# A change to a kernel

A Trainium2 kernel in Tile. Each change is traced through the code before it is run; then its result is given, and at the end why.

## The inputs

From the reference program:

~~~python
D_MODEL = 1024
BATCH = 1
SEQ = 512
DEPTH = 1
CTX_LEN = 256
GRID_W = 64
S5_WIDTH = D_MODEL // 4
S5_CH_PER_GROUP = 16
S5_GROUPS = S5_WIDTH // S5_CH_PER_GROUP
S5_STATE = 64
CONV_HEAD_DIM = 64
CONV_WIDTH = D_MODEL - S5_WIDTH
CONV_HEADS = CONV_WIDTH // CONV_HEAD_DIM
CONV_ROW_WIDTH = CONV_WIDTH // 2
CONV_TAPS = 3
D_MIX = S5_WIDTH + CONV_WIDTH
D_IN_PROJ = S5_WIDTH + 3 * CONV_WIDTH
N_EXPERT_GROUPS = 4
EXPERTS_PER_GROUP = 4
N_EXPERTS = N_EXPERT_GROUPS * EXPERTS_PER_GROUP
TOP_K_IN_GROUP = 2
D_EXPERT = D_MODEL // 2
N_MOD = 6
RMS_EPS = 1e-6
DT_MIN = 1e-3
DT_MAX = 1e-1
kernel_name = 'hybrid_s5_shortconv_hmoe_prefix_dit'
~~~

The reference program's inputs, by name, type and shape:

~~~text
x: float32 [1, 512, 1024]
c: float32 [1, 1024]
ctx: float32 [1, 256, 1024]
c_ctx: float32 [1024]
w_mod: float32 [1, 1024, 6144]
b_mod: float32 [1, 6144]
norm1_g: float32 [1, 1024]
norm2_g: float32 [1, 1024]
w_in: float32 [1, 1024, 2560]
s5_lambda_re: float32 [1, 2, 16, 64]
s5_lambda_im: float32 [1, 2, 16, 64]
s5_log_dt: float32 [1, 2, 16]
s5_b_re: float32 [1, 2, 16, 64, 16]
s5_b_im: float32 [1, 2, 16, 64, 16]
s5_c_re: float32 [1, 2, 16, 16, 64]
s5_c_im: float32 [1, 2, 16, 16, 64]
s5_d: float32 [1, 256]
w_glu: float32 [1, 256, 256]
b_glu: float32 [1, 256]
conv_w: float32 [1, 3, 768]
w_out: float32 [1, 1024, 1024]
router_group_w: float32 [1, 1024, 4]
router_group_b: float32 [1, 4]
router_expert_w: float32 [1, 1024, 16]
router_expert_b: float32 [1, 16]
expert_w1: float32 [1, 16, 1024, 512]
expert_w3: float32 [1, 16, 1024, 512]
expert_w2: float32 [1, 16, 512, 1024]
final_g: float32 [1024]
~~~

## The kernel

This version passes the check below. Parts that the changes do not touch are left out, as marked.

~~~python
from contextlib import ExitStack
import concourse.bass as bass
import concourse.tile as tile
from concourse import mybir
from concourse._compat import with_exitstack
F32 = mybir.dt.float32
F32R = mybir.dt.float32r
BF = mybir.dt.bfloat16
I32 = mybir.dt.int32
AF = mybir.ActivationFunctionType
OP = mybir.AluOpType
KB = 256
CAP = 96
@with_exitstack
def layer_kernel(
    ctx_: ExitStack, tc, x, c, ctx, c_ctx, w_mod, b_mod, norm1_g, norm2_g, w_in, s5_lambda_re,
    s5_lambda_im, s5_log_dt, s5_b_re, s5_b_im, s5_c_re, s5_c_im, s5_d, w_glu, b_glu, conv_w, w_out,
    router_group_w, router_group_b, router_expert_w, router_expert_b, expert_w1, expert_w3,
    expert_w2, final_g, out, dbg=None,
):
    nc = tc.nc
    V, S, P, T, D = nc.vector, nc.scalar, nc.gpsimd, nc.tensor, nc.sync
    X_AXIS = mybir.AxisListType.X
    def dump(name, ap):
        if dbg is not None and name in dbg:
            D.dma_start(dbg[name], ap)
    def after(q, z, why):
        tc.add_manual_dep(q.ins, z.ins.name, mybir.DependencyInfo(mybir.DependencyClass.Sync, mybir.DependencyReason.DATA),
                          reason=why)
    def dap(t, off, dims):
        return bass.AP(tensor=t.tensor, offset=t.offset + off, ap=dims)
    AR_KB = 198
    nc.alloc_sbuf_tensor("slab", [128, AR_KB * KB], F32, side="right")
    base = nc.sbuf_top
    cst = ctx_.enter_context(tc.tile_pool(name="cst", bufs=1))
    psp = ctx_.enter_context(tc.tile_pool(name="psp", bufs=1, space=bass.MemoryType.PSUM))
    drp = ctx_.enter_context(tc.tile_pool(name="drp", bufs=1, space=bass.MemoryType.DRAM))
    made = {}
    def at(kb, shape, part=128, dt=F32):
        n = 1
        for q in shape:
            n *= q
        off = int(round(kb * 1024))
        assert off + 4 * n <= AR_KB * 1024, (kb, shape)
        key = (off, n, dt)
        if key not in made:
            made[key] = nc.alloc_sbuf_tensor_at(f"b{off}_{n}_{len(made)}", [128, n], dt, offset=base + off).ap()
        a = made[key][0:part]
        if len(shape) == 1:
            return a
        names = "abcdef"[:len(shape)]
        kw = {names[i]: shape[i] for i in range(1, len(shape))}
        return a.rearrange(f"p ({' '.join(names)}) -> p {' '.join(names)}", **kw)
    def atr(kb, shape, part=128):
        return at(kb, shape, part, F32R)
    def f32(a):
        return a.bitcast(F32)
    def split(x_, hi, lo, e=None):
        S.activation(hi, x_, AF.Copy)
        return (e or V).tensor_sub(lo, x_, f32(hi))
    bank = [psp.tile([128, 512], F32, name=f"bank{i}") for i in range(8)]
    groups = {"a": [0, 1, 2, 3], "v": [4, 7], "s": [5, 6], "c": [0, 1, 2, 3], "m": [4, 7], "w": list(range(8)),
              "e": list(range(7)), "t": [7]}
    bctr = {g: 0 for g in groups}
    def nb(g="w"):
        b = bank[groups[g][bctr[g] % len(groups[g])]]
        bctr[g] += 1
        return b
    def ct(shape, dt, name):
        return cst.tile(shape, dt, name=name)
    def mm(o, l, r, start, stop):
        T.matmul(o, l, r, start=start, stop=stop)
    def mm3(o, xh, xl, wh, wl, start, stop, w_first=False):
        for n, (a, b) in enumerate(((xh, wh), (xl, wh), (xh, wl))):
            l, r = (b, a) if w_first else (a, b)
            T.matmul(o, l, r, start=start and n == 0, stop=stop and n == 2)
    R_X = R_MIN = R_SBD = 0
    R_F, R_HC, R_FC, R_H = 16, 32, 40, 48
    R_CA, R_T, R_W, R_V, R_U, R_TMP = 64, 82, 90, 102, 114, 124
    R_CONV, R_SM = 133, 138
    R_YT = R_MINT = 147
    R_RING, R_HI, R_MOD, R_ODD = 163, 175, 187, 195
    vec = at(R_ODD, [128], part=16)
    vec2 = at(R_ODD + 0.5, [128], part=44)
    XC = [at(R_X + 4 * i, [1024]) for i in range(4)] + [at(R_HC + 4 * i, [1024]) for i in range(2)]
    wm_slot = [at(R_RING + 4 * i, [8, 128]) for i in range(8)]
    R2 = at(R_ODD + 1, [128], part=32)
    LD = ct([128, 2, 8], F32, "LD")
    Bt = at(R_SM, [2, 2, 8, 16])
    Cr = at(R_SM + 2, [2, 2, 128])
    def load_mod(q):
        m = (q // 4 % 2) * 8 + q // 8 * 4 + q % 4
        D.dma_start(wm_slot[q % 8], dap(w_mod, m * 128, [[6144, 128], [6144 * 128, 8], [1, 128]]))
    def load_x(i):
        D.dma_start(XC[i], dap(x, 2 * i * 1024, [[1024, 2], [8192, 64], [1, 1024]]))
    def load_c(i):
        D.dma_start(XC[4 + i], dap(ctx, 4 * i * 1024, [[1024, 4], [8192, 32], [1, 1024]]))
    s5_loads = []
    for ri, src in enumerate((s5_lambda_re, s5_lambda_im)):
        for d in range(2):
            r0 = (ri * 2 + d) * 8
            s5_loads.append((R2[r0:r0 + 8].rearrange("r (a p) -> r a p", a=2),
                             dap(src, d * 1024, [[64, 8], [512, 2], [1, 64]])))
    for g in range(2):
        s5_loads.append((LD[g * 64:(g + 1) * 64], dap(s5_log_dt, g * 8, [[0, 64], [16, 2], [1, 8]])))
    for ri, src in enumerate((s5_b_re, s5_b_im)):
        for d in range(2):
            for g in range(2):
                s5_loads.append((Bt[g * 64:(g + 1) * 64, ri, d],
                                 dap(src, d * 16384 + g * 8192, [[16, 64], [1024, 8], [1, 16]])))
    for ri, src in enumerate((s5_c_re, s5_c_im)):
        s5_loads.append((Cr[:, ri].rearrange("r d (a p) -> r (d a) p", a=2), dap(src, 0, [[64, 128], [8192, 4], [1, 64]])))
    s5_loads.append((vec2[0:16], dap(b_mod, 0, [[128, 16], [1, 128]])))
    s5_loads.append((vec2[16:24], dap(norm1_g, 0, [[128, 8], [1, 128]])))
    s5_loads.append((vec2[24:26], dap(b_glu, 0, [[128, 2], [1, 128]])))
    s5_loads.append((vec2[26:44], dap(conv_w, 0, [[128, 18], [1, 128]])))
    def small(n):
        for _ in range(n):
            if s5_loads:
                o_, i_ = s5_loads.pop(0)
                D.dma_start(o_, i_)
    S.dma_start(vec[0:8], dap(c, 0, [[128, 8], [1, 128]]))
    S.dma_start(vec[8:16], dap(c_ctx, 0, [[128, 8], [1, 128]]))
    load_mod(0)
    load_mod(1)
# ... lines 126 to 140 left out
    P.iota(jp, pattern=[[1, 128]], base=0, channel_multiplier=-1)
    ident = ct([128, 128], F32, "ident")
    V.tensor_scalar(ident, jp, 0.0, None, op0=OP.is_equal)
    tri = ct([128, 128], BF, "tri")
    V.tensor_scalar(tri, jp, 0.0, None, op0=OP.is_gt)
# ... lines 146 to 152 left out
    def tr(o, i, n=None):
        n = i.partition_size() if n is None else n
        T.transpose(o, i, ident[0:n, 0:n])
    def rsqrt(o, ss, t):
        n = ss.shape[-1]
        v = [t[:, i * n:(i + 1) * n] for i in range(3)]
        a = t[:, 3 * n:4 * n]
        for i in range(3):
            V.tensor_scalar(v[i], ss, 4.0 ** -i / 1024, 4.0 ** -i * 1e-6, op0=OP.mult, op1=OP.add)
        V.tensor_scalar(o.bitcast(I32), v[0].bitcast(I32), 1, None, op0=OP.logical_shift_right)
        V.tensor_scalar(o.bitcast(I32), o.bitcast(I32), -1.0, float(0x5f3759df), op0=OP.mult, op1=OP.add)
        for i in range(3):
            if n == 1:
                V.scalar_tensor_tensor(a, o, o, v[i], op0=OP.mult, op1=OP.mult)
            else:
                V.tensor_mul(a, o, o)
                V.tensor_mul(a, a, v[i])
            V.scalar_tensor_tensor(o, a, -3.0, o, op0=OP.add, op1=OP.mult)
        return V.tensor_scalar(o, o, -0.125, None, op0=OP.mult)
# ... lines 172 to 210 left out
    MAGIC = 12582912.0
# ... lines 212 to 214 left out
        V.tensor_scalar(n, xc, 1.4426950408889634, MAGIC, op0=OP.mult, op1=OP.add)
# ... lines 216 to 219 left out
        V.tensor_scalar(q, r, cs[6], None, op0=OP.mult)
        for k in range(5, -1, -1):
            V.scalar_tensor_tensor(q, q, cs[k], r, op0=OP.add, op1=OP.mult)
        V.tensor_scalar(n, n, 127.0, 0.0, op0=OP.add, op1=OP.max)
        V.tensor_scalar(xc.bitcast(I32), n, 8388608.0, None, op0=OP.mult)
        V.scalar_tensor_tensor(o, q, 1.0, xc, op0=OP.add, op1=OP.mult)
    def vsincos(so, co, th, t):
        k, r, r2, ps_, pc_, q = t
        V.tensor_scalar(k, th, 0.6366197723675814, MAGIC, op0=OP.mult, op1=OP.add)
# ... lines 229 to 234 left out
        V.scalar_tensor_tensor(ps_, ps_, 0.0, r2, op0=OP.add, op1=OP.mult)
        V.scalar_tensor_tensor(ps_, ps_, -1.6666654611e-1, r2, op0=OP.add, op1=OP.mult)
        V.scalar_tensor_tensor(ps_, ps_, 1.0, r, op0=OP.add, op1=OP.mult)
        V.tensor_scalar(pc_, r2, 2.443315711809948e-5, -1.388731625493765e-3, op0=OP.mult, op1=OP.add)
        V.scalar_tensor_tensor(pc_, pc_, 0.0, r2, op0=OP.add, op1=OP.mult)
        V.scalar_tensor_tensor(pc_, pc_, 4.166664568298827e-2, r2, op0=OP.add, op1=OP.mult)
        V.scalar_tensor_tensor(pc_, pc_, -0.5, r2, op0=OP.add, op1=OP.mult)
        V.tensor_scalar(pc_, pc_, 1.0, None, op0=OP.add)
        V.tensor_scalar(q, k, 0.25, -0.375, op0=OP.mult, op1=OP.add)
        V.tensor_scalar(q, q, MAGIC, None, op0=OP.add)
        V.tensor_scalar(q, q, -MAGIC, None, op0=OP.add)
        V.scalar_tensor_tensor(q, q, -4.0, k, op0=OP.mult, op1=OP.add)
        V.tensor_scalar(r, q, 1.0, None, op0=OP.is_equal)
        V.scalar_tensor_tensor(r2, q, 3.0, r, op0=OP.is_equal, op1=OP.add)
# ... lines 249 to 252 left out
        V.tensor_scalar(k, q, 2.0, None, op0=OP.is_ge)
        V.tensor_scalar(k, k, -2.0, 1.0, op0=OP.mult, op1=OP.add)
        V.tensor_mul(so, so, k)
        V.scalar_tensor_tensor(k, q, 2.0, r, op0=OP.is_equal, op1=OP.add)
        V.tensor_scalar(k, k, -2.0, 1.0, op0=OP.mult, op1=OP.add)
        V.tensor_mul(co, co, k)
    def cmul(e, orr, oi, ar, ai, br, bi, t1, t2):
        e.tensor_mul(t1, ar, br)
        e.tensor_mul(t2, ai, bi)
        e.tensor_sub(orr, t1, t2)
        e.tensor_mul(t1, ar, bi)
        e.tensor_mul(t2, ai, br)
        e.tensor_add(oi, t1, t2)
# ... lines 266 to 275 left out
    W = at(R_W, [2, 16, 96])
    Min = at(R_MIN, [2, 2, 8, 128])
    CA = at(R_CA, [2, 2, 8, 9, 16])
    Tz = at(R_T, [16, 128])
    last_hx = [None]
    CT = at(R_SM + 2, [2, 2, 8, 16])
# ... lines 282 to 391 left out
        P.iota(jk, pattern=[[1, 16]], base=16, channel_multiplier=-1)
        m0 = ct([32, 16], F32, "m0")
        V.tensor_scalar(kd, jk, 0.0, None, op0=OP.is_equal)
        V.tensor_scalar(m0, jk, 16.0, None, op0=OP.is_equal)
# ... lines 396 to 426 left out
    def run(g, n):
        for _ in range(n):
            if next(g, 0) == 0:
                return
# ... lines 431 to 434 left out
    def norm_rows(i):
        S.activation(junk, XC[i], AF.Square, accum_out=ss1[:, i, 0:1])
        ladder = rsqrt(ss1[:, i, 1:2], ss1[:, i, 0:1], ss1[:, i, 2:6])
        S.activation(XC[i], XC[i], AF.Copy, scale=ss1[:, i, 1:2])
    for i in range(4):
        norm_rows(i)
    F = [at(R_F + 2 * k, [8, 64]) for k in range(8)]
    L = [atr(R_F + 2 * k, [8, 64]) for k in range(8)]
    H = [atr(R_H + 2 * k, [8, 64]) for k in range(8)]
    FC = [at(R_FC + k, [8, 32]) for k in range(8)]
    LC = [atr(R_FC + k, [8, 32]) for k in range(8)]
    HC = [atr(R_HC + k, [8, 32]) for k in range(8)]
# ... lines 447 to 460 left out
    def w_piece(off, e=None):
        i = pi[0] % 3
        pi[0] += 1
        D.dma_start(raw[i], dap(w_in, off, [[2560, 128], [2560 * 128, 8], [1, 128]]))
        split(raw[i], hi[i], low[i], e)
        return hi[i], low[i]
    uT = at(R_U, [2, 8, 96])
    ud = drp.tile([256, 768], F32, name="ud")
# ... lines 469 to 499 left out
    YPOS = [0, 1, 7, 6, 5, 4, 3, 2]
    Y = [at(R_YT + 2 * YPOS[k], [512]) for k in range(8)]
# ... lines 502 to 537 left out
    U = at(R_U, [16, 160])
    def s5_scan():
# ... lines 540 to 599 left out
        for g4 in range(2):
            b = nb("s")
            for g in range(4):
                gp = g4 * 4 + g
                o = b[:, g * 128:(g + 1) * 128]
                for d in range(2):
                    for ri in range(2):
                        mm(o, Sbd[:, d, ri, gp], CA[:, d, ri, gp, 1 - d:9 - d].rearrange("p a b -> p (a b)"),
                           d == 0 and ri == 0, False)
                for gg in range(2):
                    mm(b[gg * 64:(gg + 1) * 64, g * 128:(g + 1) * 128], U[:, gg * 8 + gp, 96:160],
                       Tz[:, gg * 8 + gp], False, True)
            S.activation(ys[:, g4 * 4:g4 * 4 + 4].rearrange("p g h -> p (g h)"), b, AF.Copy)
        dump("ys", ys.rearrange("p a b -> p (a b)"))
        yield
# ... lines 615 to 624 left out
        for j4 in range(2):
            b = nb("s")
            for j in range(4):
                tr(b[:, j * 128:(j + 1) * 128], gs_[:, j4 * 4 + j].rearrange("p g h -> p (g h)"))
            S.activation(gT[:, :, j4 * 4:j4 * 4 + 4, :], b.rearrange("p (j a c) -> p a j c", j=4, a=2), AF.Copy)
        wg = at(R_TMP, [2, 256])
        D.dma_start(wg, dap(w_glu, 0, [[256, 128], [256 * 128, 2], [1, 256]]))
        sg = at(R_V + 8, [2, 512])
        for mo in range(2):
            b = nb("s")
            for ki in range(2):
                mm(b, wg[:, ki, mo * 128:(mo + 1) * 128], gT[:, ki].rearrange("p j c -> p (j c)"), ki == 0, ki == 1)
            S.activation(sg[:, mo], b, AF.Sigmoid, bias=vT[:, 40 + mo:41 + mo])
            V.tensor_mul(Y[mo], gT[:, mo].rearrange("p j c -> p (j c)"), sg[:, mo])
        yield
    acc = [at(32 + 2 * q, [512]) for q in range(8)]
    mx2, sh2, A2, mx5 = (acc[2 * i:2 * i + 2] for i in range(4))
    def mod_rows():
        mslot = [at(R_MOD + 4 * i, [2, 512]) for i in range(2)]
        mi = 0
        for q in range(8):
            P.memset(acc[q], 0.0)
            acc2 = acc[7 - q % 2] if q < 6 else acc[7]
            D.dma_start(acc[q][0:1, :], dap(b_mod, 2048 + q * 512, [[512, 1], [1, 512]]))
            for k2 in range(4):
                m = mslot[mi % 2]
                mi += 1
                D.dma_start(m, dap(w_mod, 2 * k2 * 128 * 6144 + 2048 + q * 512,
                                   [[6144, 128], [6144 * 128, 2], [1, 512]]))
                for kk in range(2):
                    k = 2 * k2 + kk
                    if kk == 0 or q == 7:
                        V.scalar_tensor_tensor(acc[q], m[:, kk], sc[:, k:k + 1], acc[q], op0=OP.mult, op1=OP.add)
                    elif k2 == 0:
                        S.activation(acc2, m[:, kk], AF.Copy, scale=sc[:, k:k + 1])
                    else:
                        S.activation(m[:, kk], m[:, kk], AF.Copy, scale=sc[:, k:k + 1])
                        P.tensor_add(acc2, acc2, m[:, kk])
                if k2 == 3 and q < 7:
                    P.tensor_add(acc[q], acc[q], acc2)
                yield
            b = nb("m")
            mm(b, ones_f, acc[q], True, True)
            if q // 2 == 2:
                g2 = at(195, [512])
                D.dma_start(g2, dap(norm2_g, (q % 2) * 512, [[0, 128], [1, 512]]))
                V.scalar_tensor_tensor(acc[q], b, 1.0, g2, op0=OP.add, op1=OP.mult)
            else:
                S.activation(acc[q], b, AF.Copy)
    td = drp.tile([640, 1024], F32, name="td")
    yd = drp.tile([640, 1024], F32, name="yd")
    tab = drp.tile([6 * CAP * 16, 4], I32, name="tab")
# ... lines 677 to 690 left out
    run(mods_, 99)
    if dbg is not None and "Y" in dbg:
        for k in range(8):
            D.dma_start(dbg["Y"][:, k * 512:(k + 1) * 512], Y[k])
    colF = ct([128, 4], F32, "colF")
    P.iota(colF, pattern=[[128, 4]], base=0, channel_multiplier=1, allow_small_or_imprecise_dtypes=True)
    eI = ct([128, 16], F32, "eI")
    P.iota(eI, pattern=[[1, 16]], base=0, channel_multiplier=0, allow_small_or_imprecise_dtypes=True)
    dec = ct([128, 4], F32, "dec")
    P.iota(dec, pattern=[[-1, 4]], base=4, channel_multiplier=0, allow_small_or_imprecise_dtypes=True)
    slotI = ct([128, CAP], F32, "slotI")
    P.iota(slotI, pattern=[[1, CAP]], base=0, channel_multiplier=0, allow_small_or_imprecise_dtypes=True)
    dumpF = ct([128, 1], F32, "dumpF")
    P.iota(dumpF, pattern=[[0, 1]], base=512, channel_multiplier=1, allow_small_or_imprecise_dtypes=True)
    tileF = ct([128, 4, 2], F32, "tileF")
    P.iota(tileF, pattern=[[1, 4], [0, 2]], base=0, channel_multiplier=0, allow_small_or_imprecise_dtypes=True)
    Dt = ct([128, 4, 2, 6], BF, "Dt")
    P.memset(Dt, 1.0)
    V.tensor_copy(Dt[:, :, :, 1], colF[:, 0:1, None].to_broadcast([128, 4, 2]))
    V.tensor_copy(Dt[:, :, :, 2], tileF)
    wr = ct([128, 8, 20], F32, "wr")
    P.dma_start(wr[:, :, 0:4], dap(router_group_w, 0, [[4, 128], [512, 8], [1, 4]]))
    P.dma_start(wr[:, :, 4:20], dap(router_expert_w, 0, [[16, 128], [2048, 8], [1, 16]]))
    rb = ct([128, 20], F32, "rb")
    P.dma_start(rb[:, 0:4], dap(router_group_b, 0, [[0, 128], [1, 4]]))
    P.dma_start(rb[:, 4:20], dap(router_expert_b, 0, [[0, 128], [1, 16]]))
    ring = [0, 4, 8, 12, 16, 20, 24, 28, 48, 52, 56, 60, 163, 167, 171, 175, 179, 183]
    ring += [147, 151, 155, 159, 64, 68, 72, 76, 108, 112] + [40, 191] + [80, 84, 88, 92]
    hps = [116, 120, 124, 128, 132, 136, 140]
    pieces = []
    w13 = [[(src[0, e, k2 * 256:(k2 + 1) * 256].rearrange("(k p) f -> p k f", p=128), [2, 512])
            for src in (expert_w1, expert_w3) for k2 in range(4)] for e in range(16)] + [[]]
    w2 = [[(expert_w2[0, e, k * 128:(k + 1) * 128], [1024]) for k in range(4)] for e in range(16)]
    AHEAD, LEAD, REST = 6, 3, 2
    pieces += w13[0] + w2[0] + w13[1][0:LEAD]
    for e in range(1, 16):
        pieces += w13[e][LEAD:8] + w13[e + 1][0:LEAD]
        if e < 14:
            pieces += w2[e]
        elif e == 14:
            pieces += w2[14][0:4 - REST]
        else:
            pieces += w2[14][4 - REST:4] + w2[15]
    n_load = [0]
    n_split = [0]
    def load_to(n):
        while n_load[0] <= min(n, len(pieces) - 1):
            src, sh = pieces[n_load[0]]
            d = D.dma_start(at(ring[n_load[0] % len(ring)], sh), src)
            loads.append(d)
            if n_load[0] >= len(ring):
                after(d, loads[n_load[0] - 6], "few loads in flight")
            n_load[0] += 1
    loads = []
    late = []
    def split_to(n):
        while n_split[0] <= min(n, len(pieces) - 1):
            m = n_split[0]
            sh = pieces[m][1]
            r = ring[m % len(ring)]
            with ExitStack() as es:
                for q in late if len(hps) <= m < 24 else []:
                    es.enter_context(tc.issue_after(q.ins))
                split(at(r, sh), atr(hps[m % len(hps)], sh), atr(r, sh), P if m == 190 or 12 <= m < 187 and m % 3 == 2 else None)
            n_split[0] += 1
    XR = [at(80 + 4 * i, [1024]) for i in range(4)]
    YL = [atr(R_YT + 2 * YPOS[k], [512]) for k in range(8)]
    YH = [atr(64 + 2 * k, [512]) for k in range(8)]
    NWO = 5
    wor = [at(96 + 4 * i, [512]) for i in range(NWO)]
    wol = [atr(96 + 4 * i, [512]) for i in range(NWO)]
    woh = [atr(98 + 4 * i, [512]) for i in range(NWO)]
    order = [2, 3, 4, 5, 6, 0, 1, 7]
    todo = [(h, k) for h in range(2) for k in order]
    psb = [[bank[4 + i] for i in range(4)], [bank[i] for i in range(4)]]
    lgb = bank[6]
    wo_last = [None]
    def wo_load(n):
        if n < 16:
            h, k = todo[n]
            wo_last[0] = D.dma_start(wor[n % NWO], w_out[0, k * 128:(k + 1) * 128, h * 512:(h + 1) * 512])
    def wo_mm(n):
        h, k = todo[n]
        i = n % NWO
        P.tensor_mul(wor[i], wor[i], mx2[h])
        split(wor[i], woh[i], wol[i])
        if h == 0:
            split(Y[k], YH[k], YL[k])
        for q in range(4):
            l = slice(q * 128, q * 128 + 128)
            mm3(psb[h][q], YH[k][:, l], YL[k][:, l], woh[i], wol[i], n % 8 == 0, n % 8 == 7)
    for n in range(NWO):
        wo_load(n)
    load_to(1)
    for i in range(4):
        D.dma_start(XR[i], dap(x, 2 * i * 1024, [[1024, 2], [8192, 64], [1, 1024]]))
    zt = at(187, [1024])
    zb = zt.bitcast(BF)
    P.memset(zt, 0.0)
    D.dma_start(yd[512:640, :], zt)
    D.dma_start(td[512:640, :], zt)
    for n in range(8):
        wo_mm(n)
        wo_load(n + NWO)
        with tc.issue_after(wo_last[0].ins):
            load_to(min(2 + n if n < 8 else 10 + 2 * (n - 8), 17))
    AST = ct([128, 2, 8], F32, "AST")
    crow = ct([128, 20], F32, "crow")
    wrA = ct([128, 8, 20], F32, "wrA")
    b = bank[3]
    for j, src in enumerate((A2, sh2)):
        for k in range(8):
            tr(b[:, j * 8 + k:j * 8 + k + 1], src[k // 4][0:1, k % 4 * 128:(k % 4 + 1) * 128])
    V.tensor_copy(AST.rearrange("p a b -> p (a b)"), b[:, 0:16])
    V.tensor_mul(wrA, wr, AST[:, 0, :, None].to_broadcast([128, 8, 20]))
    for k in range(8):
        mm(b[:, 32:52], AST[:, 1, k:k + 1].to_broadcast([128, 128]), wr[:, k], k == 0, k == 7)
    V.tensor_add(crow, b[:, 32:52], rb)
    Mb = ct([128, 4, 16], BF, "Mb")
    OF = ct([128, 4, 2, 4, 4], F32, "OF")
    RM = ct([128, 4, 16], F32, "RM")
    G12 = ct([128, 4, 2], F32, "G12")
    ss2 = ct([128, 2, 4], F32, "ss2")
    rs = ct([128, 4], F32, "rs")
    rst = ct([128, 16], F32, "rst")
    tTs = [at(187 + 2 * i, [4, 128]) for i in range(4)]
    junk2 = at(144, [256]).bitcast(BF)
    def add_x(i, h):
        r = slice(h * 512, h * 512 + 512)
        V.tensor_add(XR[i][:, r], psb[h][i], XR[i][:, r])
    lg_mm, act_copy = [None], [None]
    def logits(i, h):
        r = slice(h * 512, h * 512 + 512)
        b = bank[(4, 5, 7)[i % 3]]
        for k in range(4):
            tr(b[:, k * 128:(k + 1) * 128], XR[i][:, (h * 4 + k) * 128:(h * 4 + k + 1) * 128])
        D.dma_start(yd[i * 128:(i + 1) * 128, r], XR[i][:, r])
        S.activation(junk2, XR[i][:, r], AF.Square, accum_out=ss2[:, h, i:i + 1])
        tT = tTs[i]
        if i == 3 or h == 0:
            act_copy[0] = S.activation(tT.rearrange("p a b -> p (a b)"), b, AF.Copy)
        else:
            V.tensor_copy(tT.rearrange("p a b -> p (a b)"), b)
        for k in range(4):
            lg_mm[0] = T.matmul(lgb[:, i * 32:i * 32 + 20], tT[:, k], wrA[:, h * 4 + k], start=False, stop=h == 1 and k == 3,
                     skip_group_check=True)
    for i in range(4):
# ... lines 838 to 840 left out
        logits(i, 0)
    for n in range(8, 16):
        wo_mm(n)
        wo_load(n + NWO)
        with tc.issue_after(wo_last[0].ins):
            load_to(min(2 + n if n < 8 else 10 + 2 * (n - 8), 17))
    for i in range(4):
        add_x(i, 1)
        logits(i, 1)
    load_to(29)
    with tc.issue_after(lg_mm[0].ins):
        for _ in range(22):
            mm(bank[3][:, 0:256], ones_b, ones_f.bitcast(BF), True, True)
    V.tensor_add(ss2[:, 0], ss2[:, 0], ss2[:, 1])
    rsqrt(rs, ss2[:, 0], rst)
    for i in range(4):
        S.activation(XR[i], XR[i], AF.Copy, scale=rs[:, i:i + 1])
        D.dma_start(td[i * 128:(i + 1) * 128, :], XR[i])
    lg = ct([128, 4, 20], F32, "lg")
    V.tensor_mul(lg, lgb[:, 0:128].rearrange("p (i n) -> p i n", i=4)[:, :, 0:20], rs[:, :, None].to_broadcast([128, 4, 20]))
    V.tensor_add(lg, lg, crow[:, None, :].to_broadcast([128, 4, 20]))
    def top(val, oh, mx, w):
        sh = list(val.shape)
        bc = lambda q: q[:, :, :, None].to_broadcast(sh)
        V.reduce_max(mx, val, axis=X_AXIS)
        V.tensor_tensor(oh, val, bc(mx), op=OP.is_equal)
        V.tensor_mul(oh, oh, dec[:, None, None, :].to_broadcast(sh))
        V.reduce_max(w, oh, axis=X_AXIS)
        V.tensor_tensor(oh, oh, bc(w), op=OP.is_equal)
    gs1, gp_, dm = (ct([128, 4], F32, q) for q in ("gs1", "gp_", "dm"))
    pe, w4, m2 = (ct([128, 4, 4], F32, q) for q in ("pe", "w4", "m2"))
# ... lines 872 to 884 left out
    b = bank[7]
    mm(b[:, 0:64], tri, Mb.rearrange("p i e -> p (i e)"), True, False)
    for q in range(3):
        for i in range(q + 1, 4):
            mm(b[:, i * 16:i * 16 + 16], ones_b, Mb[:, q], False, q == 2)
    V.tensor_scalar(RM, Mb, -4096.0, 4096.0, op0=OP.mult, op1=OP.add)
    V.tensor_add(RM, RM, b[:, 0:64].rearrange("p (i e) -> p i e", i=4))
    X0 = [bank[0], bank[1]]
    gate = ct([CAP, 16], F32, "gate")
    idx = ct([CAP, 16], I32, "idx")
    OH0 = [ct([128, CAP], F32, f"OH0{i}") for i in range(4)]
    for i in range(4):
        last_oh = V.tensor_scalar(OH0[i], slotI, RM[:, i, 0:1], None, op0=OP.is_equal)
    late += [last_oh, act_copy[0]]
    for k in range(8):
        for i in range(4):
            mm(X0[k // 4][:, k % 4 * CAP:(k % 4 + 1) * CAP], XR[i][:, k * 128:(k + 1) * 128], OH0[i], i == 0, i == 3)
    groups["w"] = [2, 3, 6, 7, 4, 5, 0, 1]
    bctr["w"] = 0
    XG, YO = 187, 36
    XHs, XLs = [96, 102], [99, 105]
    sil, hh, hT_h, hT_l = 32, 34, 144, 145.5
    def gather(e):
        if e > 15:
            return
        xg = at(XG, [1024], part=CAP)
        return P.indirect_dma_start(out=xg, out_offset=None, in_=td[:, :],
                             in_offset=bass.IndirectOffsetOnAxis(ap=idx[:, e:e + 1], axis=0),
                             bounds_check=639, oob_is_err=True)
    def add_rows(src, ix):
        P.indirect_dma_start(out=yd[:, :], out_offset=bass.IndirectOffsetOnAxis(ap=ix, axis=0),
                             in_=src, in_offset=None, bounds_check=639, oob_is_err=True, compute_op=OP.add)
    st = {}
    def columns(e, h):
        if e > 15:
            return
        if e == 0:
            st["x", e, h] = X0[h]
            return
        xg = at(XG, [1024], part=CAP)
        b = st["x", e, h] = nb()
        for k in range(4):
            q = h * 4 + k
            tr(b[:, k * CAP:(k + 1) * CAP], xg[:, q * 128:(q + 1) * 128])
    def modulated(e, h):
        if e > 15:
            return
        b = st["x", e, h]
        z = at(XLs[e % 2], [8, CAP])[:, h * 4:h * 4 + 4]
        for k in range(4):
            q = h * 4 + k
            if h == 0:
                S.activation(z[:, k], b[:, k * CAP:(k + 1) * CAP], AF.Identity, scale=AST[:, 0, q:q + 1],
                             bias=AST[:, 1, q:q + 1])
            else:
                V.tensor_scalar(z[:, k], b[:, k * CAP:(k + 1) * CAP], AST[:, 0, q:q + 1], AST[:, 1, q:q + 1],
                                op0=OP.mult, op1=OP.add)
    def parts(e, h):
        if e > 15:
            return
        z = at(XLs[e % 2], [8, CAP])[:, h * 4:h * 4 + 4]
        split(z, atr(XHs[e % 2], [8, CAP])[:, h * 4:h * 4 + 4], atr(XLs[e % 2], [8, CAP])[:, h * 4:h * 4 + 4])
    n_used = [0]
    def used():
        n_used[0] += 1
        load_to(n_used[0] + len(ring) - 1)
        split_to(n_used[0] + AHEAD - 1)
    def piece(q=0):
        n = n_used[0] + q
        sh = pieces[n][1]
        return atr(hps[n % len(hps)], sh), atr(ring[n % len(ring)], sh)
    def up_(e, w, k2):
        if e > 15:
            return
        if k2 == 0:
            st["h", e, w] = nb()
        b = st["h", e, w]
        XH, XL = atr(XHs[e % 2], [8, CAP]), atr(XLs[e % 2], [8, CAP])
        wh, wl = piece()
        for kk in range(2):
            k = 2 * k2 + kk
            mm3(b[0:CAP], XH[:, k], XL[:, k], wh[:, kk], wl[:, kk], k == 0, k == 7)
    def gated(e):
        S.activation(at(sil, [512], part=CAP), st["h", e, 0][0:CAP], AF.Silu)
    def hidden(e):
        s_, h_ = at(sil, [512], part=CAP), at(hh, [512], part=CAP)
        V.tensor_mul(h_, s_, st["h", e, 1][0:CAP])
    def ht(e):
        p = (hT_h, hT_l) if e < 15 else (XHs[0], XHs[0] + 1.5)
        return [atr(q, [4, CAP]) for q in p]
    def hidden_t(e):
        h_ = at(hh, [512], part=CAP)
        b = nb()
        for k in range(4):
            tr(b[:, k * CAP:(k + 1) * CAP], h_[:, k * 128:(k + 1) * 128])
        split(b[:, 0:4 * CAP].rearrange("p (a b) -> p a b", a=4), *ht(e))
    def down(e, k, hs=(0, 1)):
        if k == 0 and hs[0] == 0:
            st["y", e] = [nb(), nb()]
        yb = st["y", e]
        hH, hL = ht(e)
        wh, wl = piece(k if len(hs) == 1 else 0)
        for h in hs:
            r = slice(h * 512, h * 512 + 512)
            mm3(yb[h][0:CAP], hH[:, k], hL[:, k], wh[:, r], wl[:, r], k == 0, k == 3)
    def rows(e, hs=(0, 1)):
        if e < 0:
            return
        yb = st["y", e]
        yt = at(YO if e < 15 else XG, [1024], part=CAP)
        for h in hs:
            r = slice(h * 512, h * 512 + 512)
            V.scalar_tensor_tensor(yt[:, r], yb[h][0:CAP], gate[:, e:e + 1], mx5[h][0:CAP], op0=OP.mult, op1=OP.mult)
        if e < 15:
            add_rows(yt, idx[:, e:e + 1])
    for h in range(2):
        columns(0, h)
        modulated(0, h)
        parts(0, h)
    with tc.issue_after(last_oh.ins):
        V.tensor_sub(pe, gl, gm.to_broadcast([128, 4, 4]))
        S.activation(pe, pe, AF.Exp)
        V.reduce_sum(gs1, pe, axis=X_AXIS)
        V.reciprocal(gp_, gs1)
        V.tensor_sub(w4, m2, m1)
        V.tensor_mul(w4, w4, ohg)
        V.reduce_sum(dm, w4, axis=X_AXIS)
        S.activation(dm, dm, AF.Exp)
        g1, g2_ = G12[:, :, 0], G12[:, :, 1]
        V.tensor_scalar(g1, dm, 1.0, None, op0=OP.add)
# ... lines 1015 to 1017 left out
        G = ct([128, 4, 2], F32, "G")
# ... lines 1019 to 1024 left out
    em = at(195, [4, 2, 16])
    V.tensor_mul(em, of, RM[:, :, None, :].to_broadcast([128, 4, 2, 16]))
    V.reduce_sum(rk, em, axis=X_AXIS)
    Aoh = at(195, [4 * CAP]).bitcast(BF).rearrange("p (j s) -> p j s", j=8)
    Boh = at(32, [384]).bitcast(BF).rearrange("p (j e f) -> p j e f", j=8, e=16)
    V.tensor_tensor(Aoh, slotI[:, None, :].to_broadcast([128, 8, CAP]),
                    rk.rearrange("p i k -> p (i k)")[:, :, None].to_broadcast([128, 8, CAP]), op=OP.is_equal)
    V.tensor_tensor(Boh, OF.rearrange("p i k g e -> p (i k) (g e)")[:, :, :, None].to_broadcast([128, 8, 16, 6]),
                    Dt.rearrange("p i k f -> p (i k) f")[:, :, None, :].to_broadcast([128, 8, 16, 6]), op=OP.mult)
    slot_b = bank[5][0:CAP, 0:96]
    for j in range(8):
        mm(slot_b, Aoh[:, j], Boh[:, j].rearrange("p e f -> p (e f)"), j == 0, j == 7)
    sl3 = slot_b.rearrange("p (e f) -> p e f", f=6)
    slt = at(196.5, [16, 6], part=CAP)
    V.tensor_copy(slt, sl3)
    V.tensor_add(gate, slt[:, :, 3], slt[:, :, 4])
    V.tensor_add(gate, gate, slt[:, :, 5])
    idf = ct([CAP, 16], F32, "idf")
    V.scalar_tensor_tensor(idf, slt[:, :, 2], 128.0, slt[:, :, 1], op0=OP.mult, op1=OP.add)
    V.tensor_scalar(slt[:, :, 0], slt[:, :, 0], dumpF[0:CAP], dumpF[0:CAP], op0=OP.mult, op1=OP.subtract)
    V.tensor_sub(idx, idf, slt[:, :, 0])
    b = bank[4]
    for q in range(4):
        mm(b[:, 0:16], ones_b, Mb[:, q], q == 0, q == 3)
    cntI = ct([128, 17], I32, "cntI")
    cntF = ct([128, 17], F32, "cntF")
    V.tensor_copy(cntF[:, 0:16], b[:, 0:16])
    V.reduce_max(cntF[:, 16:17], cntF[:, 0:16], axis=X_AXIS)
    V.tensor_copy(cntI, cntF)
    fr = [ring[(len(pieces) + q) % len(ring)] for q in range(12)]
    yL_ = [at(fr[q], [1024]) for q in range(4)]
    fg = at(fr[4], [1024])
    yH, yl = atr(fr[5], [1024], part=CAP), atr(fr[6], [1024], part=CAP)
    yf = [at(fr[8 + q], [1024]) for q in range(4)]
    ss3 = ct([128, 2, 4], F32, "ss3")
# ... lines 1060 to 1064 left out
    def final_loads():
        for i in range(4):
            D.dma_start(yL_[i], yd[i * 128:(i + 1) * 128, :])
    def final_parts(h):
        yt, r = at(XG, [1024], part=CAP), half[h]
        S.activation(yH[:, r], yt[:, r], AF.Copy)
        V.tensor_sub(yl[:, r], yt[:, r], f32(yH[:, r]))
    def placed(h):
        for i in range(4):
            b = st["f", i, h] = nb()
            mm(b, oT[:, i], yH[:, half[h]], True, False)
            mm(b, oT[:, i], yl[:, half[h]], False, (i, h) not in by_pe)
    by_pe = ((3, 0), (3, 1))
    def added(i, h):
        if (i, h) in by_pe:
            mm(st["f", i, h], ident, yL_[i][:, half[h]], False, True)
        else:
            V.tensor_add(yL_[i][:, half[h]], yL_[i][:, half[h]], st["f", i, h])
    def total(i, h):
        return st["f", i, h] if (i, h) in by_pe else yL_[i][:, half[h]]
    def squared(i, h):
        S.activation(at(fr[7], [512]), total(i, h), AF.Square, accum_out=ss3[:, h, i:i + 1])
    def by_g(i, h):
        P.tensor_mul(yf[i][:, half[h]], yL_[i][:, half[h]], fg[:, half[h]])
    def rooted(q):
        c = slice(2 * q, 2 * q + 2)
        V.tensor_add(ss3[:, 0, c], ss3[:, 0, c], ss3[:, 1, c])
        S.activation(rs3[:, c], ss3[:, 0, c], AF.Sqrt, scale=4.0 / 1024, bias=eps4)
        V.tensor_scalar(t3[:, 0, c], ss3[:, 0, c], -4.0 / 1024, -4e-6, op0=OP.mult, op1=OP.add)
    def root(q):
        c = slice(2 * q, 2 * q + 2)
        o, v, a = rs3[:, c], t3[:, 0, c], t3[:, 1, c]
        V.reciprocal(o, o)
        V.tensor_mul(a, o, o)
        V.tensor_mul(a, a, v)
        V.scalar_tensor_tensor(o, a, 3.0, o, op0=OP.add, op1=OP.mult)
    def store(i, y, r):
        D.dma_start(dap(out, 2 * i * 1024 + r.start, [[1024, 2], [8192, 64], [1, r.stop - r.start]]), y[:, r])
    def done(i, h, e):
        r, c = half[h], slice(i, i + 1)
        if e is V:
            V.scalar_tensor_tensor(yf[i][:, r], total(i, h), rs3[:, c], fg[:, r], op0=OP.mult, op1=OP.mult)
        elif e is D:
            V.tensor_scalar(yf[i][:, r], yf[i][:, r], rs3[:, c], None, op0=OP.mult)
        elif e is S:
            S.activation(yf[i][:, r], yf[i][:, r], AF.Copy, scale=rs3[:, c])
        else:
            P.tensor_scalar(yf[i][:, r], yf[i][:, r], rs3[:, c], None, op0=OP.mult)
        store(i, yf[i], r)
    gather(1)
    load_to(len(ring) - 1)
    oT = atr(195, [4, 128], part=CAP)
    with tc.manual_schedule(engines={mybir.EngineType.PE, mybir.EngineType.DVE, mybir.EngineType.Activation, mybir.EngineType.Pool}):
        split_to(AHEAD - 1)
# ... lines 1119 to 1132 left out
        used()
        up_(0, 1, 3)
        hidden(0)
        columns(1, 0)
        columns(1, 1)
        used()
        hidden_t(0)
        gather(2)
        down(0, 0)
        modulated(1, 0)
        modulated(1, 1)
        used()
        down(0, 1)
        parts(1, 0)
        used()
        down(0, 2)
        parts(1, 1)
        used()
        down(0, 3)
        used()
# ... lines 1153 to 1158 left out
        for e in range(1, 14):
            if e == 8:
                for i in range(4):
                    V.tensor_scalar(OH0[i], slotI, RM[:, i, 15:16], None, op0=OP.is_equal)
            up_(e, 0, 3)
            columns(e + 1, 0)
            used()
            columns(e + 1, 1)
            gather(e + 2)
            up_(e, 1, 0)
            rows(e - 1)
            gated(e)
            used()
            modulated(e + 1, 0)
            up_(e, 1, 1)
            used()
            modulated(e + 1, 1)
            parts(e + 1, 0)
            up_(e, 1, 2)
            used()
            parts(e + 1, 1)
            up_(e, 1, 3)
            hidden(e)
            used()
            up_(e + 1, 0, 0)
            used()
# ... lines 1185 to 1197 left out
            if e == 8:
                b = nb()
                for i in range(4):
                    tr(b[0:CAP, i * 128:(i + 1) * 128], OH0[i])
                S.activation(oT.rearrange("p a b -> p (a b)"), b[0:CAP], AF.Copy)
        up_(14, 0, 3)
        columns(15, 0)
        used()
        columns(15, 1)
        gather(16)
        up_(14, 1, 0)
        rows(13)
        gated(14)
        used()
        modulated(15, 0)
        up_(14, 1, 1)
        used()
        modulated(15, 1)
        parts(15, 0)
        up_(14, 1, 2)
        used()
        parts(15, 1)
        up_(14, 1, 3)
        hidden(14)
        used()
        up_(15, 0, 0)
        used()
# ... lines 1225 to 1252 left out
        final_loads()
        after(D.dma_start(fg, dap(final_g, 0, [[0, 128], [1, 1024]])), loads[-1], "the weights come first")
        for k in range(4):
            down(15, k, (0,))
# ... lines 1257 to 1300 left out
    with tc.If(nmax > CAP):
        add_rows(at(XG, [1024], part=CAP), idx[:, 15:16])
# ... lines 1303 to 1310 left out
        for i in range(4):
            V.scalar_tensor_tensor(re, RM[:, i], 16.0, eI, op0=OP.mult, op1=OP.add)
            V.tensor_mul(em2, OF[:, i].rearrange("p k g e -> p k (g e)"), re[:, None, :].to_broadcast([128, 2, 16]))
            V.reduce_sum(df, em2, axis=X_AXIS)
# ... lines 1315 to 1320 left out
        with tc.For_i(0, 16, 1) as e:
            ne = nc.values_load(cntI[0:1, bass.ds(e, 1)], min_val=0, max_val=512)
            with tc.If(ne > CAP):
                with tc.For_i(1, 6, 1) as q:
                    rq = ct([CAP, 4], I32, "rq")
                    D.dma_start(rq, tab.rearrange("(q s e) f -> q s e f", q=6, e=16)
                                [bass.ds(q, 1), :, bass.ds(e, 1)].rearrange("q s e f -> (q s) (e f)"))
                    xg = at(XG, [1024], part=CAP)
                    P.indirect_dma_start(out=xg, out_offset=None, in_=td[:, :],
                                         in_offset=bass.IndirectOffsetOnAxis(ap=rq[:, 0:1], axis=0),
                                         bounds_check=639, oob_is_err=True)
                    XT = at(XHs[1], [8, CAP])
                    for k in range(8):
                        b = nb()
                        tr(b[:, 0:CAP], xg[:, k * 128:(k + 1) * 128])
                        V.tensor_scalar(XT[:, k], b[:, 0:CAP], AST[:, 0, k:k + 1], AST[:, 1, k:k + 1],
                                        op0=OP.mult, op1=OP.add)
                    hb = [nb(), nb()]
                    wt = at(XHs[0], [2, 512])
                    for b, src in zip(hb, (expert_w1, expert_w3)):
                        for k2 in range(4):
                            D.dma_start(wt, src[0, bass.ds(e, 1), k2 * 256:(k2 + 1) * 256]
                                        .rearrange("o (k p) f -> p (o k) f", p=128))
                            for kk in range(2):
                                mm(b[0:CAP], XT[:, 2 * k2 + kk], wt[:, kk], k2 + kk == 0, k2 + kk == 4)
                    s_, h_ = at(sil, [512], part=CAP), at(hh, [512], part=CAP)
                    S.activation(s_, hb[0][0:CAP], AF.Silu)
# ... lines 1348 to 1354 left out
                    yb = [nb(), nb()]
                    wt2 = at(XHs[0], [1024])
                    for k in range(4):
                        D.dma_start(wt2, expert_w2[0, bass.ds(e, 1), k * 128:(k + 1) * 128].rearrange("o p f -> (o p) f"))
                        for h in range(2):
                            mm(yb[h][0:CAP], hT[:, k], wt2[:, h * 512:h * 512 + 512], k == 0, k == 3)
                    for h in range(2):
                        V.scalar_tensor_tensor(yt[:, h * 512:h * 512 + 512], yb[h][0:CAP], rq[:, 1:2].bitcast(F32),
# ... lines 1363 to 1374 left out
_INS = ['x', 'c', 'ctx', 'c_ctx', 'w_mod', 'b_mod', 'norm1_g', 'norm2_g', 'w_in', 's5_lambda_re',
# ... lines 1376 to 1378 left out
_OUTS = [((1, 512, 1024), 'float32')]
def kernel(**inputs):
# ... lines 1381 to 1387 left out
    for name in _INS:
# ... lines 1389 to 1392 left out
        args.append(nc.dram_tensor(f"in_{name}_dram", a.shape, _mybir.dt.from_np(a.dtype), kind="ExternalInput").ap())
    for i, (shape, dtype) in enumerate(_OUTS):
        dt = _mybir.dt.from_np(_np.dtype(dtype))
        args.append(nc.dram_tensor(f"out_{i}_dram", shape, dt, kind="ExternalOutput").ap())
# ... lines 1397 to 1402 left out
~~~

## The check

Each version is built for the chip and then run in the instruction-level simulator with its race detector on. The run must end, and the outputs must be finite and agree with the reference within bounds. A version can fail by a data race, a semaphore race, a deadlock, NaN or inf, wrong values, a read of memory that it has not written, or a refusal by the build. The simulator fills memory that was never written with NaN and refuses most reads of bytes that still belong to an earlier tile. Tile gives a tile its slot at its first write; tiles of one tag take their slots in the order in which the code first writes them, while other ready work may be reordered; a deadlock over slots is found when the kernel is built.

## Change 1, to the kernel above

~~~diff
--- before.py
+++ after.py
@@ -88,13 +88,17 @@
     LD = ct([128, 2, 8], F32, "LD")
     Bt = at(R_SM, [2, 2, 8, 16])
     Cr = at(R_SM + 2, [2, 2, 128])
+    def x_rows(o, i):
+        for j in range(2):
+            D.dma_start(o[j * 64:(j + 1) * 64], dap(x, (2 * i + j) * 1024, [[8192, 64], [1, 1024]]))
     def load_mod(q):
         m = (q // 4 % 2) * 8 + q // 8 * 4 + q % 4
         D.dma_start(wm_slot[q % 8], dap(w_mod, m * 128, [[6144, 128], [6144 * 128, 8], [1, 128]]))
     def load_x(i):
-        D.dma_start(XC[i], dap(x, 2 * i * 1024, [[1024, 2], [8192, 64], [1, 1024]]))
+        x_rows(XC[i], i)
     def load_c(i):
-        D.dma_start(XC[4 + i], dap(ctx, 4 * i * 1024, [[1024, 4], [8192, 32], [1, 1024]]))
+        for j in range(4):
+            D.dma_start(XC[4 + i][j * 32:(j + 1) * 32], dap(ctx, (4 * i + j) * 1024, [[8192, 32], [1, 1024]]))
     s5_loads = []
     for ri, src in enumerate((s5_lambda_re, s5_lambda_im)):
         for d in range(2):
@@ -715,7 +719,7 @@
     P.dma_start(rb[:, 0:4], dap(router_group_b, 0, [[0, 128], [1, 4]]))
     P.dma_start(rb[:, 4:20], dap(router_expert_b, 0, [[0, 128], [1, 16]]))
     ring = [0, 4, 8, 12, 16, 20, 24, 28, 48, 52, 56, 60, 163, 167, 171, 175, 179, 183]
-    ring += [147, 151, 155, 159, 64, 68, 72, 76, 108, 112] + [40, 191] + [80, 84, 88, 92]
+    ring += [147, 151, 155, 159, 108, 112, 191, 40] + [64, 68, 72, 76] + [80, 84, 88, 92]
     hps = [116, 120, 124, 128, 132, 136, 140]
     pieces = []
     w13 = [[(src[0, e, k2 * 256:(k2 + 1) * 256].rearrange("(k p) f -> p k f", p=128), [2, 512])
@@ -751,9 +755,10 @@
             with ExitStack() as es:
                 for q in late if len(hps) <= m < 24 else []:
                     es.enter_context(tc.issue_after(q.ins))
-                split(at(r, sh), atr(hps[m % len(hps)], sh), atr(r, sh), P if m == 190 or 12 <= m < 187 and m % 3 == 2 else None)
+                split(at(r, sh), atr(hps[m % len(hps)], sh), atr(r, sh), None)
             n_split[0] += 1
     XR = [at(80 + 4 * i, [1024]) for i in range(4)]
+    XA = [at(64 + 4 * i, [1024]) for i in range(4)]
     YL = [atr(R_YT + 2 * YPOS[k], [512]) for k in range(8)]
     YH = [atr(64 + 2 * k, [512]) for k in range(8)]
     NWO = 5
@@ -783,7 +788,7 @@
         wo_load(n)
     load_to(1)
     for i in range(4):
-        D.dma_start(XR[i], dap(x, 2 * i * 1024, [[1024, 2], [8192, 64], [1, 1024]]))
+        x_rows(XR[i], i)
     zt = at(187, [1024])
     zb = zt.bitcast(BF)
     P.memset(zt, 0.0)
@@ -847,15 +852,14 @@
     for i in range(4):
         add_x(i, 1)
         logits(i, 1)
-    load_to(29)
+    for i in range(4):
+        V.tensor_mul(XA[i], XR[i], at(40, [1024]))
+    load_to(25)
     with tc.issue_after(lg_mm[0].ins):
         for _ in range(22):
             mm(bank[3][:, 0:256], ones_b, ones_f.bitcast(BF), True, True)
     V.tensor_add(ss2[:, 0], ss2[:, 0], ss2[:, 1])
     rsqrt(rs, ss2[:, 0], rst)
-    for i in range(4):
-        S.activation(XR[i], XR[i], AF.Copy, scale=rs[:, i:i + 1])
-        D.dma_start(td[i * 128:(i + 1) * 128, :], XR[i])
     lg = ct([128, 4, 20], F32, "lg")
     V.tensor_mul(lg, lgb[:, 0:128].rearrange("p (i n) -> p i n", i=4)[:, :, 0:20], rs[:, :, None].to_broadcast([128, 4, 20]))
     V.tensor_add(lg, lg, crow[:, None, :].to_broadcast([128, 4, 20]))
@@ -894,11 +898,11 @@
     idx = ct([CAP, 16], I32, "idx")
     OH0 = [ct([128, CAP], F32, f"OH0{i}") for i in range(4)]
     for i in range(4):
-        last_oh = V.tensor_scalar(OH0[i], slotI, RM[:, i, 0:1], None, op0=OP.is_equal)
+        last_oh = (V.tensor_scalar(OH0[i], slotI, RM[:, i, 0:1], rs[:, i:i + 1], op0=OP.is_equal, op1=OP.mult))
     late += [last_oh, act_copy[0]]
     for k in range(8):
         for i in range(4):
-            mm(X0[k // 4][:, k % 4 * CAP:(k % 4 + 1) * CAP], XR[i][:, k * 128:(k + 1) * 128], OH0[i], i == 0, i == 3)
+            mm(X0[k // 4][:, k % 4 * CAP:(k % 4 + 1) * CAP], XA[i][:, k * 128:(k + 1) * 128], OH0[i], i == 0, i == 3)
     groups["w"] = [2, 3, 6, 7, 4, 5, 0, 1]
     bctr["w"] = 0
     XG, YO = 187, 36
@@ -918,32 +922,25 @@
     def columns(e, h):
         if e > 15:
             return
-        if e == 0:
-            st["x", e, h] = X0[h]
-            return
         xg = at(XG, [1024], part=CAP)
         b = st["x", e, h] = nb()
         for k in range(4):
             q = h * 4 + k
             tr(b[:, k * CAP:(k + 1) * CAP], xg[:, q * 128:(q + 1) * 128])
-    def modulated(e, h):
-        if e > 15:
-            return
-        b = st["x", e, h]
-        z = at(XLs[e % 2], [8, CAP])[:, h * 4:h * 4 + 4]
-        for k in range(4):
-            q = h * 4 + k
-            if h == 0:
-                S.activation(z[:, k], b[:, k * CAP:(k + 1) * CAP], AF.Identity, scale=AST[:, 0, q:q + 1],
-                             bias=AST[:, 1, q:q + 1])
-            else:
-                V.tensor_scalar(z[:, k], b[:, k * CAP:(k + 1) * CAP], AST[:, 0, q:q + 1], AST[:, 1, q:q + 1],
-                                op0=OP.mult, op1=OP.add)
     def parts(e, h):
         if e > 15:
             return
-        z = at(XLs[e % 2], [8, CAP])[:, h * 4:h * 4 + 4]
+        z = st["x", e, h][:, 0:4 * CAP].rearrange("p (a b) -> p a b", a=4)
         split(z, atr(XHs[e % 2], [8, CAP])[:, h * 4:h * 4 + 4], atr(XLs[e % 2], [8, CAP])[:, h * 4:h * 4 + 4])
+    def first_parts(h):
+        z = at(XLs[0], [8, CAP])[:, h * 4:h * 4 + 4]
+        for k in range(4):
+            b = X0[h][:, k * CAP:(k + 1) * CAP]
+            if h == 0:
+                S.activation(z[:, k], b, AF.Identity, bias=AST[:, 1, k:k + 1])
+            else:
+                V.tensor_scalar(z[:, k], b, AST[:, 1, 4 + k:5 + k], None, op0=OP.add)
+        split(z, atr(XHs[0], [8, CAP])[:, h * 4:h * 4 + 4], atr(XLs[0], [8, CAP])[:, h * 4:h * 4 + 4])
     n_used = [0]
     def used():
         n_used[0] += 1
@@ -998,9 +995,7 @@
         if e < 15:
             add_rows(yt, idx[:, e:e + 1])
     for h in range(2):
-        columns(0, h)
-        modulated(0, h)
-        parts(0, h)
+        first_parts(h)
     with tc.issue_after(last_oh.ins):
         V.tensor_sub(pe, gl, gm.to_broadcast([128, 4, 4]))
         S.activation(pe, pe, AF.Exp)
@@ -1043,6 +1038,9 @@
     V.scalar_tensor_tensor(idf, slt[:, :, 2], 128.0, slt[:, :, 1], op0=OP.mult, op1=OP.add)
     V.tensor_scalar(slt[:, :, 0], slt[:, :, 0], dumpF[0:CAP], dumpF[0:CAP], op0=OP.mult, op1=OP.subtract)
     V.tensor_sub(idx, idf, slt[:, :, 0])
+    for i in range(4):
+        V.scalar_tensor_tensor(XR[i], XA[i], rs[:, i:i + 1], at(36, [1024]), op0=OP.mult, op1=OP.add)
+        D.dma_start(td[i * 128:(i + 1) * 128, :], XR[i])
     b = bank[4]
     for q in range(4):
         mm(b[:, 0:16], ones_b, Mb[:, q], q == 0, q == 3)
@@ -1099,7 +1097,8 @@
         V.tensor_mul(a, a, v)
         V.scalar_tensor_tensor(o, a, 3.0, o, op0=OP.add, op1=OP.mult)
     def store(i, y, r):
-        D.dma_start(dap(out, 2 * i * 1024 + r.start, [[1024, 2], [8192, 64], [1, r.stop - r.start]]), y[:, r])
+        for j in range(2):
+            D.dma_start(dap(out, (2 * i + j) * 1024 + r.start, [[8192, 64], [1, r.stop - r.start]]), y[j * 64:(j + 1) * 64, r])
     def done(i, h, e):
         r, c = half[h], slice(i, i + 1)
         if e is V:
@@ -1139,8 +1138,6 @@
         hidden_t(0)
         gather(2)
         down(0, 0)
-        modulated(1, 0)
-        modulated(1, 1)
         used()
         down(0, 1)
         parts(1, 0)
@@ -1169,10 +1166,8 @@
             rows(e - 1)
             gated(e)
             used()
-            modulated(e + 1, 0)
             up_(e, 1, 1)
             used()
-            modulated(e + 1, 1)
             parts(e + 1, 0)
             up_(e, 1, 2)
             used()
@@ -1209,10 +1204,8 @@
         rows(13)
         gated(14)
         used()
-        modulated(15, 0)
         up_(14, 1, 1)
         used()
-        modulated(15, 1)
         parts(15, 0)
         up_(14, 1, 2)
         used()
@@ -1333,8 +1326,7 @@
                     for k in range(8):
                         b = nb()
                         tr(b[:, 0:CAP], xg[:, k * 128:(k + 1) * 128])
-                        V.tensor_scalar(XT[:, k], b[:, 0:CAP], AST[:, 0, k:k + 1], AST[:, 1, k:k + 1],
-                                        op0=OP.mult, op1=OP.add)
+                        V.tensor_copy(XT[:, k], b[:, 0:CAP])
                     hb = [nb(), nb()]
                     wt = at(XHs[0], [2, 512])
                     for b, src in zip(hb, (expert_w1, expert_w3)):
~~~

### Trace

1. Hunks in order.
- `x_rows`, `load_x`, `load_c`: one DMA becomes 2 or 4 on partition slices of `XC`.
- `ring`: the tail is reordered to 108, 112, 191, 40, 64..76, 80..92.
- `split_to`: the subtraction always goes to V.
- `XA`: new views at slab KiB 64, 68, 72, 76.
- The `XR` loads go through `x_rows`.
- New `XA[i] = XR[i] * at(40, [1024])`; `load_to(29)` becomes `load_to(25)`; the `rs` scaling of `XR` and the early `td` stores are removed.
- `OH0` is multiplied by `rs`; the `X0` matmuls read `XA`.
- `modulated` is removed, `parts` splits straight from PSUM, `first_parts` adds only the shift.
- New `XR[i] = XA[i]*rs + at(36, [1024])`, then the `td` stores.
- `store` is split in two; `modulated` calls are dropped; the overflow path copies only.

2. Split DMAs. The old pattern `[[1024, 2], [8192, 64], [1, 1024]]` puts row offset (2i+j)·1024 + 8192·q on partition 64j+q. The new code writes `o[j*64:(j+1)*64]` from the same offset. For i=3, j=1, q=63 the last element is 7168+516096+1023 = 524287, the end of x. `load_c` at i=1, j=3, q=31 ends at 7168+253952+1023 = 262143, the end of ctx. `store` mirrors this. Mapping and bounds are unchanged.

3. What do KiB 40 and 36 hold? `acc[q]` is `at(32 + 2 * q, [512])`, and `mx2, sh2, A2, mx5` take pairs: `mx2` 32–36, `sh2` 36–40, `A2` 40–44, `mx5` 44–48. So `at(40, [1024])` covers `acc[4]`, `acc[5]`, and `at(36, [1024])` covers `acc[2]`, `acc[3]`. `mm(b, ones_f, acc[q], True, True)` and the following evacuation leave the same row on all 128 partitions, so they serve as row-broadcast operands. The arithmetic: old z = (x·rs)·A + sh per column; new `td` = (x·A)·rs + sh. These agree. For expert 0, the matmul gives Σ_p XA[p,f]·onehot[p,s]·rs[p], and `first_parts` adds sh by `AST[:, 1, k]` for h=0 and `AST[:, 1, 4 + k]` for h=1. That also agrees.

4. Are those bytes written under another name than the one read? `made` is keyed by `(off, n, dt)`, so `at(40, [1024])` is a different tensor from `acc[4]`. It is the key that `at(R_FC...)` does not share but a ring slot at 40 with 1024 elements does. The writer is `mod_rows`, finished before the new read. Ordering between aliasing names must follow addresses in this kernel: `split(at(r, sh), ..., atr(r, sh))` writes through the F32R name, and `wor[i]` (F32) and `wol[i]` (F32R) alias, with `wo_load` rewriting `wor` after matmuls read `wol`, with no manual edge. The bytes were written last by `acc`, so they are initialised; whether the simulator accepts a read under the wider name is not settled by any line here. A like case is `zt = at(187, [1024])` against `tTs`, but those are writes. `at(r, sh)` loaded as F32 and read as... the same name; `modulated` formerly wrote `z` as F32 and `split` rewrote it as F32R. A read across names does occur in `f32(hi)` only as a bitcast of one tensor. This remains an open risk, not a shown fault.

5. Is KiB 40 overwritten before `XA` is formed? New ring indices: 0–17 as before, 18–21 = 147..159, 22 = 108, 23 = 112, 24 = 191, 25 = 40, 26–29 = 64..76, 30–33 = 80..92; the length is still 34. In the `wo_mm` loops `load_to` is capped at 17 (KiB 183). The four `tensor_mul` reads are traced before `load_to(25)`, whose last load writes `at(40, ...)`. Piece 25 has 1024 elements, the same key as the read, so the write-after-read edge exists under one name. The transposes of `A2` into `AST` come earlier. Closed by program order.

6. Slot 24 is KiB 191–195, overlapping `tTs[2]`, `tTs[3]` (191, 193). `load_to(25)` is traced after the last `logits(i, 1)`; the old `load_to(29)` reached 191 at index 29 at the same place. The logits matmuls are traced first, so the load is ordered behind them.

7. `XA` at 64–80 overlaps `YH` (64+2k). The last `YH` readers are in `wo_mm(15)`, traced before, and `XR[i]` depends on those matmuls through `add_x(i, 1)`: `XA[0]` covers `YH[0]`, `YH[1]`, and the final n=15 has k=7, traced later on TensorE than all reads of k=0, 1. The Trainium skill, page TensorE: Matmul & The Clock Gate, says matmuls complete in program order. `XA[3]` covers `YH[7]` and waits on `psb[1][3]`, the last group. The ordering of aliasing names by address, as in step 4, closes this.

8. When are slots 26–33 loaded? `load_to(len(ring) - 1)` = 33 is traced after `gather(1)`, after the new `XR` writes and `td` stores. Nothing between calls `load_to`. `XA` and `XR` are both consumed before it, and the loads use the same keys as `XA[i]` and `XR[i]`. Had the ring kept 64..76 at 22–25, `XA` would have been lost; the reorder avoids that.

9. KiB 36–40 is also `YO`. `rows(0)` writes `at(36, [1024], part=CAP)` much later, under the same key as the new read. `Boh` spans 32–33.5, `sil` and `hh` 32–36. `sh2` is intact when read.

10. `XR[i]` is overwritten after `D.dma_start(yd[...], XR[i][:, r])` and the Square reads; same tile, tracked. `gather(1)` reads `td` after the four stores. Rows 512–639 of `td` are zeros; empty slots now get 0 rather than sh, finite, and they scatter to dump rows.

11. PSUM lifetime in `parts`. The bank from `columns(e+1, h)` is now held until `parts`. Group "w" has 8 banks. For e=1 start: `columns(1,0)`, `columns(1,1)`, `hidden_t(0)`, `down(0,0)` (two) take five consecutive banks before `parts(1, 0)`. In the loop: two for `columns`, one for `up_(e, 1, 0)`, then both `parts`. Neither wraps onto a held bank. In `split`, ScalarE reads the bank and VectorE then reads it with `f32(hi)` in SBUF: one PSUM input, which the Trainium skill, page PSUM — Partial Sum Buffer, allows, and V waits on `hi`. `hidden_t` has this form, with engine V since `e` is None.

12. At e == 8 `OH0` is rebuilt without `rs`, as `oT` needs. The new `tensor_scalar` has two fp32 pointer scalars of one dtype, both SBUF from partition 0. The lines that might also use `OH0` or `td` in the overflow branch are left out. The overflow path's copy matches the modulated `td`.

13. Weighing. No certain fault was found. The riskiest new access is the read of `at(40, [1024])` and `at(36, [1024])` over bytes written as `acc`; `mod_rows` writes them first, and `load_to(25)` follows the read. The residual risk is a refusal of that read or an untracked alias. The forecast is a pass.

Verdict before the run: it passes the check (chance of passing: 77 in 100).

### Result

The version read memory that it had not written, or went out of bounds.

~~~text
RuntimeError: Attempt to read data for sbuf tensor b40960_1024_181_2480 (id: 230) accessed memory that's potentially conflicting with
  - b40960_512_115_993 (line 47, id: 142)
  - b43008_512_116_994 (line 47, id: 143)
~~~

## Trying a fix

Step 4 named this risk. The refused `b40960_1024` is `at(40, [1024])`; the conflicting `b40960_512` and `b43008_512` are `acc[4]` and `acc[5]`, the tensors last written there. Reads must use `A2[h]`, and `sh2[h]` for the same slip at `at(36, [1024])`.

~~~diff
--- before.py
+++ after.py
@@ -854,5 +854,6 @@
         logits(i, 1)
     for i in range(4):
-        V.tensor_mul(XA[i], XR[i], at(40, [1024]))
+        for h in range(2):
+            V.tensor_mul(XA[i][:, h * 512:(h + 1) * 512], XR[i][:, h * 512:(h + 1) * 512], A2[h])
     load_to(25)
     with tc.issue_after(lg_mm[0].ins):
@@ -1040,5 +1041,7 @@
     V.tensor_sub(idx, idf, slt[:, :, 0])
     for i in range(4):
-        V.scalar_tensor_tensor(XR[i], XA[i], rs[:, i:i + 1], at(36, [1024]), op0=OP.mult, op1=OP.add)
+        for h in range(2):
+            V.scalar_tensor_tensor(XR[i][:, h * 512:(h + 1) * 512], XA[i][:, h * 512:(h + 1) * 512], rs[:, i:i + 1],
+                                   sh2[h], op0=OP.mult, op1=OP.add)
         D.dma_start(td[i * 128:(i + 1) * 128, :], XR[i])
     b = bank[4]
~~~

Each half now reads the tensor that `mod_rows` wrote, and the two halves cover all 1024 columns of `XA[i]` and `XR[i]` before either is read whole. No space is added; four instructions become eight at each place. The later load into slot 40 and the write of `YO` overlap the new readers by address, as they did the `AST` transposes. The remaining risk is a use of KiB 36 to 40 in left-out lines, or a fault further on. A pass is likely. Chance of passing: 82 in 100.

The patched version passed the check.

The run confirms that reading `A2[h]` and `sh2[h]` removes the refusal; the patched version was not run on a chip. As far as the printed code shows, the patch only quiets the check. It reads the same bytes with the same values through the names under which they were written, adds no wait by hand and keeps the change, at the cost of two half-width instructions for each wide one. The `sh2[h]` edit was not tested alone, so no run shows that it was needed.

## Why change 1 failed

The rule is the checker's, stated with the check: most reads of bytes that still belong to an earlier tile are refused. Before the change, the name `at(40, [1024])` was a ring slot, written by `load_to` before `split` read it. Likely only the checker objects: the addresses and contents are the same, so the chip would be unharmed as long as Tile orders aliases by address, which the ring loads already rely on.

The trace in hindsight. Step 4 reached the line and established that `at(40, [1024])` "is a different tensor from `acc[4]`". It then said that acceptance of the read "is not settled by any line here". That was false: the check states that the simulator refuses most reads of bytes that still belong to an earlier tile.

The step assumed that initialised bytes suffice. Its precedents (`zt` against `tTs`, `wor` against `wol`) were writes over another name, and `f32(hi)` was a bitcast of one tensor. The printed code has no write under key `(40960, 1024, F32)` before the `tensor_mul`, because `load_to(25)` comes after it. No reordering supplies one, so step 13 was wrong to conclude that there was no certain fault. It named this read the riskiest new access, but should have forecast the failure instead of a "residual risk".

Step 9's "`sh2` is intact when read" holds for the bytes only. `at(36, [1024])` is the name of `XC[5]`, since overwritten through `acc[2]` and `acc[3]`. Step 10's "empty slots now get 0 rather than sh" is false for expert 0, whose empty slots still get sh from `first_parts`; the failure does not turn on it. The bounds of step 2, the ring indices of step 5 and the bank counts of step 11 recount correctly.

To carry over. When a change reads slab bytes through an `at(...)` of a new offset, size or dtype, check that the last write to those bytes was made under that same key. If it was made under narrower or other names, expect the simulator to refuse most such reads even though the values are right.
